# A change to a kernel

A Trainium2 kernel in Tile for eight cores. Each change is traced through the code before it is run; then its result is given, and at the end why.

## The inputs

From the reference program:

~~~python
D_MODEL = 1024
BATCH = 1
SEQ = 256
DEPTH = 2
HEAD_DIM = 64
N_HEADS = D_MODEL // HEAD_DIM
H_DIL = (N_HEADS * 3) // 8
H_FOX = (N_HEADS - H_DIL) // 2
H_SB = N_HEADS - H_DIL - H_FOX
DIL_PATTERNS = ((128, 1), (512, 4), (2048, 16))
BLOCK = 128
D_FF = ((8 * D_MODEL // 3 + 127) // 128) * 128
N_EXPERTS = 8
TOP_K = 2
N_DENSE = (DEPTH + 1) // 2
N_MOE = DEPTH // 2
PROJ_OUT = 3 * D_MODEL + H_FOX
EPS = 1e-6
NEG = -1e30
kernel_name = "hybrid_dilated_fox_stickbreaking_moe_block"
_drawn_inputs = setup_float32
def setup_float32(seed: int = 0) -> dict:
    key = jax.random.key(0)
    ks = jax.random.split(key, 16)
    f32 = jnp.float32
    sd = D_MODEL ** -0.5
    sf = D_FF ** -0.5
    return {
        "x": jax.random.normal(ks[0], (BATCH, SEQ, D_MODEL), f32),
        "mix_norm": 1.0 + 0.05 * jax.random.normal(ks[1], (DEPTH, D_MODEL), f32),
        "w_in": sd * jax.random.normal(ks[2], (DEPTH, D_MODEL, PROJ_OUT), f32),
        "forget_bias": 1.0 + 0.5 * jax.random.normal(ks[3], (DEPTH, H_FOX), f32),
        "head_norm": 1.0 + 0.05 * jax.random.normal(ks[4], (DEPTH, D_MODEL), f32),
        "w_out": sd * jax.random.normal(ks[5], (DEPTH, D_MODEL, D_MODEL), f32),
        "ffn_norm": 1.0 + 0.05 * jax.random.normal(ks[6], (DEPTH, D_MODEL), f32),
        "dense_w_gate": sd * jax.random.normal(ks[7], (N_DENSE, D_MODEL, D_FF), f32),
        "dense_w_up": sd * jax.random.normal(ks[8], (N_DENSE, D_MODEL, D_FF), f32),
        "dense_w_down": sf * jax.random.normal(ks[9], (N_DENSE, D_FF, D_MODEL), f32),
        "router_w": sd * jax.random.normal(ks[10], (N_MOE, D_MODEL, N_EXPERTS), f32),
        "moe_w_gate": sd * jax.random.normal(ks[11], (N_MOE, N_EXPERTS, D_MODEL, D_FF), f32),
        "moe_w_up": sd * jax.random.normal(ks[12], (N_MOE, N_EXPERTS, D_MODEL, D_FF), f32),
        "moe_w_down": sf * jax.random.normal(ks[13], (N_MOE, N_EXPERTS, D_FF, D_MODEL), f32),
        "final_norm": 1.0 + 0.05 * jax.random.normal(ks[14], (D_MODEL,), f32),
    }
def setup_float32(seed=0):
    import zlib
    import numpy as np
    out = dict(_drawn_inputs(seed))
    spreads = {}
    factors = {}
    for name, (base, spread) in spreads.items():
        noise = np.random.default_rng([zlib.crc32(name.encode()), seed]).standard_normal(out[name].shape)
        drawn = base * np.exp(spread * noise) if base else spread * noise
        out[name] = __import__('jax').numpy.asarray(drawn.astype(out[name].dtype))
    for name, factor in factors.items():
        out[name] = (out[name] * factor).astype(out[name].dtype)
    return out
def setup_inputs():
    return {k: jnp.asarray(v).astype(jnp.bfloat16) for k, v in setup_float32(0).items()}
~~~

## The kernel

This version passes the check below. Parts that the changes do not touch are left out, as marked.

~~~python
import numpy as np
import ml_dtypes
import concourse.bass as bass
from concourse import mybir
BF = mybir.dt.bfloat16
F32 = mybir.dt.float32
FH = mybir.dt.float16
DI = mybir.DependencyInfo(mybir.DependencyClass.Sync, mybir.DependencyReason.DATA)
ACT = mybir.ActivationFunctionType
ALU = mybir.AluOpType
AX = mybir.AxisListType
CORES = ("core_a", "core_b", "hbm")
G8 = [list(range(8))]
EPS = 1e-6
NEG = -1e30
CAP = 128
NMASK = 1536
SLOT_B = [8 + (c + 3) % 8 for c in range(8)]
def input_shard_spec():
    return {
        "w_out": (None, None, CORES),
        "dense_w_gate": (None, None, CORES),
        "dense_w_up": (None, None, CORES),
        "dense_w_down": (None, None, CORES),
        "moe_w_gate": (None, CORES, None, None),
        "moe_w_up": (None, CORES, None, None),
        "moe_w_down": (None, CORES, None, None),
    }
def _tables():
    q = np.arange(256)[:, None]
    k = np.arange(256)[None, :]
    d = q - k
    mult = ((d >= 0) & (d <= 128)).astype(np.float64)
    mult += (d >= 0) & (d % 4 == 0)
    mult += (d >= 0) & (d % 16 == 0)
    dil = np.where(mult > 0, np.log(np.maximum(mult, 1.0)), NEG).astype(np.float32)
    causal = np.where(d >= 0, 0.0, NEG).astype(np.float32)
    strict = np.where(d > 0, 0.0, NEG).astype(np.float32)
    def cols(m):
        return np.concatenate([m[:128, :128], m[128:, :]], axis=1)
    def bf(m):
        return m.astype(ml_dtypes.bfloat16)
    masks = np.zeros((8, 128, NMASK), ml_dtypes.bfloat16)
    cst = np.zeros((8, 128, 32), np.float32)
    kk = np.arange(128)[:, None]
    kf = np.arange(128)[None, :]
    for c in range(8):
        sb = 1.0 if c < 5 else 0.0
        a = cols(dil if c < 6 else causal)
        hi = bf(a)
        lo = np.where(a > -1e29, a - hi.astype(np.float32), 0.0)
        masks[c, :, 0:384], masks[c, :, 384:768] = hi, bf(lo)
        masks[c, :, 768:1152] = bf(cols(strict if c < 5 else causal))
        masks[c, :, 1152:1280] = bf(np.full((128, 128), -sb))
        masks[c, :, 1280:1408] = bf(-sb * (kk >= kf))
        masks[c, :, 1408:1472] = 1.0
        masks[c, :, 1472:1536] = 1.0 - sb
        cst[c, :, 0] = np.log(np.expm1(2.0 ** (-8.0 * (c + 1) / 6))) if c < 6 else 0.0
        cst[c, :, 1] = -1e4 if c < 5 else 0.0
        cst[c, 64:, 2] = sb * EPS ** 0.5
        cst[c, :, 3] = 1.0 - sb
# ... lines 62 to 67 left out
    uu[:, 0:128] = np.eye(128)
    uu[:, 128:384] = kk <= np.arange(256)[None, :]
    uu[:, 384:512] = kk <= kf
    uu[:, 512:640] = np.arange(1, 129)[None, :]
    uu[:, 640:768] = ((kk // 64) == (kf // 64)) / 64.0
    return masks, cst, uu
class InOrder:
    def __init__(self, tc, eng):
        self._tc, self._eng = tc, eng
    def __getattr__(self, name):
        f = getattr(self._eng, name)
        def call(*a, **k):
            r = f(*a, **k)
            if hasattr(r, "ins"):
                self._tc.keep_in_program_order(r)
            return r
        return call
def kernel(tc, ins, outs):
    nc = tc.nc
    V, S, T, SP = (InOrder(tc, e) for e in (nc.vector, nc.scalar, nc.tensor, nc.sync))
    P = nc.gpsimd
# ... lines 89 to 95 left out
    with tc.sbuf_pool(name="wt", bufs=1) as W, tc.sbuf_pool(name="act", bufs=1) as A, \
            tc.sbuf_pool(name="tmp", bufs=2) as B, tc.psum_pool(name="ps", bufs=1) as PS:
        def bank(i, shape, dtype=F32, name=None):
            return PS.tile(shape, dtype, tag=f"bank{i}", name=name or f"bank{i}")
        def after(d, anchor):
            if anchor is not None:
                tc.add_manual_dep(d.ins, anchor.ins.name, DI, reason="pace")
            return d
        xin = A.tile([128, 2, 1024], BF, name="xin", tag="g0")
        uu = W.tile([128, 768], BF, name="uu")
        S.dma_start(out=xin[:, 1, :], in_=x[0, 128:256, :])
        wf = [W.tile([128, 8, 5], BF, name=f"wf{l}") for l in range(2)]
        S.dma_start(out=wf[0][:], in_=w_in[0].rearrange("(k p) e -> p k e", p=128)[:, :, 3072:3077])
# ... lines 109 to 111 left out
        ident, U0, U1 = uu[:, 0:128], uu[:, 128:384], uu[:, 384:512]
        iota1, blk = uu[:, 512:640], uu[:, 640:768]
        onescol = uu[:, 256:257]
        offA = pid * 64
        offB = 512 + ((pid + 3) % 8) * 64
        wq, wk, wv, wo = [], [], [], []
        for l in range(2):
            wqk = W.tile([128, 2, 8, 128], BF, name=f"wqk{l}", tag=f"wqk{l}")
            wq.append(wqk[:, 0])
            wk.append(wqk[:, 1])
            wv.append(W.tile([128, 8, 128], BF, name=f"wv{l}"))
            wo.append(W.tile([128, 8, 128], BF, name=f"wo{l}"))
        cst = W.tile([128, 32], F32, name="cst")
        masks = W.tile([128, NMASK], BF, name="masks")
        gv8 = W.tile([8, 128], BF, name="gv8")
        hng = W.tile([128, 2], BF, name="hng")
        def win_loads(l):
            src = w_in[l].rearrange("(k p) e -> p k e", p=128)
            return [(dst[:, :, 64 * s_:64 * s_ + 64], src[:, :, bass.ds(off + j * 1024, 64)])
                    for j, dst in ((2, wv[l]), (1, wk[l]), (0, wq[l])) for s_, off in ((0, offA), (1, offB))]
        def load_wf(l, anchor=None):
            src = w_in[l].rearrange("(k p) e -> p k e", p=128)
            after(SP.dma_start(out=wf[l][:], in_=src[:, :, 3072:3077]), anchor)
        def load_wo(l, anchor=None):
            src = ins["w_out"][l].rearrange("(h p) m -> p h m", p=64)
            after(SP.dma_start(out=wo[l][0:64, :, :], in_=src[:, 0:8, :]), anchor)
            after(SP.dma_start(out=wo[l][64:128, 0:5, :], in_=src[:, 11:16, :]), anchor)
            after(SP.dma_start(out=wo[l][64:128, 5:8, :], in_=src[:, 8:11, :]), anchor)
        SP.dma_start(out=gv8[:], in_=ins["mix_norm"][0].rearrange("(k p) -> k p", p=128))
        for o_, i_ in win_loads(0):
            SP.dma_start(out=o_, in_=i_)
        pidg = P.partition_id()
        offAg = pidg * 64
        offBg = 512 + ((pidg + 3) % 8) * 64
        P.dma_start(out=cst[:], in_=cst_d[bass.ds(pidg, 1), :, :].rearrange("a p f -> (a p) f"))
        fb = W.tile([128, 2, 5], BF, name="fb")
        P.dma_start(out=fb[:], in_=ins["forget_bias"][:, :].partition_broadcast(128))
        SP.dma_start(out=masks[:], in_=masks_d[bass.ds(pid, 1), :, :].rearrange("a p f -> (a p) f"))
        SP.dma_start(out=uu[:, 128:768], in_=uu_d[:, 128:768])
        gown = W.tile([128, 4], BF, name="gown")
# ... lines 152 to 154 left out
        xo = A.tile([128, 2, 128], BF, name="xo")
# ... lines 156 to 159 left out
        wg0 = W.tile([128, 8, 352], BF, name="wg0", tag="wg0")
        wu0 = W.tile([128, 8, 352], BF, name="wu0", tag="wu0")
        wd0 = W.tile([128, 8, 3, 128], BF, name="wd0", tag="wd0")
# ... lines 163 to 166 left out
        rwb = W.tile([128, 8], BF, name="rwb")
        P.dma_start(out=rwb[:], in_=ins["router_w"][0, bass.ds(pidg * 128, 128), :])
        gfin = W.tile([128, 128], BF, name="gfin")
        P.dma_start(out=gfin[:], in_=ins["final_norm"][bass.ds(pidg * 128, 128)].partition_broadcast(128))
        wge = W.tile([128, 8, 2816], BF, name="wge")
        wue = W.tile([128, 8, 2816], BF, name="wue")
        wde_tags = [f"wde{i}" for i in range(7)] + ["wqk0", "wg0", "wu0", "wd0"]
        wde = []
        sg = ins["moe_w_gate"][0, 0].rearrange("(k p) f -> p k f", p=128)
        su = ins["moe_w_up"][0, 0].rearrange("(k p) f -> p k f", p=128)
        sd = ins["moe_w_down"][0, 0].rearrange("(b p) m -> p b m", p=128)
        chunks = []
        for g in range(6):
            f0, f1 = g * 512, min(2816, g * 512 + 512)
            for kh in range(2):
                chunks.append((wge[:, 4 * kh:4 * kh + 4, f0:f1], sg[:, 4 * kh:4 * kh + 4, f0:f1]))
            for kh in range(2):
                chunks.append((wue[:, 4 * kh:4 * kh + 4, f0:f1], su[:, 4 * kh:4 * kh + 4, f0:f1]))
            for b in range(4 * g, min(22, 4 * g + 4), 2):
                chunks.append((b, sd[:, b:b + 2, :]))
        def prefetch(n, anchor=None):
            while n > 0 and chunks:
                dst, src = chunks.pop(0)
                if isinstance(dst, int):
                    wd_t = W.tile([128, 2, 1024], BF, name=f"wde_t{dst // 2}", tag=wde_tags[dst // 2])
                    wde.append(wd_t)
                    dst = wd_t[:]
                if n == 0.5:
                    m = dst.shape[1] // 2
                    chunks.insert(0, (dst[:, m:], src[:, m:]))
                    dst, src = dst[:, 0:m], src[:, 0:m]
                n -= 1
                after(SP.dma_start(out=dst, in_=src), anchor)
        class Exchange:
            def __init__(self, outs_, sems):
                self.cm = tc.collective(replica_groups=G8, shared_outs=[o[:] for o in outs_], sems=sems)
                self.cc, self.n, self.incs = self.cm.__enter__(), 0, []
            def gather(self, out, in_, pat, **kw):
                sem = self.cc.sems[self.n]
                self.n += 1
                k = dict(rearrange=pat) if kw.get("a2a") else dict(repeat=pat)
                inc = self.cc.remote_dma_broadcast_einops(out, in_, remote_sem=sem, **k)
                self.incs.append((sem, inc))
            def wait(self, *tiles):
                for (sem, inc), t_ in zip(self.incs, tiles):
                    self.cc.wait_inc(sem, inc, acquire=[t_[:]])
                self.incs = []
            def close(self):
                self.cm.__exit__(None, None, None)
        prefetch(2)
        ones = W.tile([128, 256], F32, name="ones")
        V.memset(ones[:], 1.0)
        eps_t = W.tile([128, 1], F32, name="eps_t")
        V.memset(eps_t[:], EPS)
        identf = W.tile([128, 128], F32, name="identf")
        identh = W.tile([128, 128], FH, name="identh")
        g32 = W.tile([128, 8], F32, name="g32")
        gown32 = W.tile([128, 3], F32, name="gown32")
        hng32 = W.tile([128, 2], F32, name="hng32")
        wsel = [W.tile([128, 8, 2], BF, name=f"wsel{l}") for l in range(2)]
        wf_s = [W.tile([128, 8, 2], F32, name=f"wfs{l}") for l in range(2)]
        fbs = [W.tile([128, 2], F32, name=f"fbs{l}") for l in range(2)]
        def forget_cols(l):
            for j in range(2):
                sel = cst[:, 16 + 5 * j:21 + 5 * j]
                t5 = B.tile([128, 8, 5], F32, tag="t5", name="t5")
                V.tensor_tensor(t5[:], wf[l][:], sel.unsqueeze(1).to_broadcast([128, 8, 5]), op=ALU.mult)
                V.tensor_reduce(wf_s[l][:, :, j], t5[:], axis=AX.X, op=ALU.add)
                t6 = B.tile([128, 5], F32, tag="t6", name="t6")
                V.tensor_tensor(t6[:], fb[:, l, :], sel, op=ALU.mult)
                V.tensor_reduce(fbs[l][:, j:j + 1], t6[:], axis=AX.X, op=ALU.add)
            V.tensor_tensor(fbs[l][:], fbs[l][:], cst[:, 0:2], op=ALU.add)
            V.tensor_copy(wsel[l][:], wf_s[l][:])
        def warm(n, b=7, src=None):
            ps = bank(b, [128, 512])
            for _ in range(n):
                T.matmul(ps[:], ident, uu[:, 0:512] if src is None else src, start=True, stop=True)
        def rstd(out, ss, scale):
            tmp = B.tile([128, 8], F32, tag="rs", name="rs")
            n = ss.shape[-1]
            S.activation(tmp[:, 0:n], ss, ACT.Ln, bias=eps_t[:], scale=scale)
            S.activation(out, tmp[:, 0:n], ACT.Exp, scale=-0.5)
        def bcast_r(r_tok, ps, name):
            for t in range(2):
                T.matmul(ps[:, t * 128:(t + 1) * 128], r_tok[:, t:t + 1].to_broadcast([128, 128]), identf[:],
                         start=True, stop=True)
            R = A.tile([128, 256], F32, name=name, tag="R")
            V.tensor_copy(R[:], ps[:, 0:256])
            return R
        ss0 = A.tile([128, 2], F32, name="ss0")
        junk = A.tile([128, 1024], BF, name="junk", tag="k2")
        for t in range(2):
            S.activation(junk[:], xin[:, t, :], ACT.Square, accum_out=ss0[:, t:t + 1])
        r0 = A.tile([128, 2], F32, name="r0")
        rstd(r0[:], ss0[:], 1.0 / 1024)
        ghT = A.tile([128, 8, 256], FH, name="ghT0", tag="g1")
# ... lines 263 to 276 left out
        hT = A.tile([128, 256], F32, name="hT_x", tag="hA")
        mA, mL, mB = masks[:, 0:384], masks[:, 384:768], masks[:, 768:1152]
        def mask_z():
            zT = bank(4, [128, 384])
            for b in range(3):
                c_ = slice(b * 128, b * 128 + 128)
                T.matmul(zT[:, c_], mB[:, c_], ident, start=(b == 0), stop=False)
            return zT
# ... lines 285 to 297 left out
        def gh_bufs(name):
            return (A.tile([128, 8, 256], FH, name=f"ghT_{name}", tag=("g0" if name == "f0" else "g4")),
                    A.tile([128, 8, 2], F32, name=f"ssa_{name}"))
        def attention(l, ghT, r_tok, hcur):
# ... lines 302 to 310 left out
            y = A.tile([128, 2, 2], F32, name=f"y{l}", tag="y")
            ym = A.tile([128, 2, 2], F32, name=f"ym{l}", tag="ym")
            lf = A.tile([128, 2, 2], FH, name=f"lf{l}", tag="lf")
            def forget_mm():
                for t in range(2):
                    for k in range(8):
                        T.matmul(pv[:, t, 128:130], ghT[:, k, t * 128:(t + 1) * 128], wsel[l][:, k, :],
                                 start=(k == 0), stop=(k == 7))
            def forget_in():
                for t in range(2):
                    V.scalar_tensor_tensor(y[:, t, :], pv[:, t, 128:130], r_tok[:, t:t + 1], fbs[l][:], op0=ALU.mult, op1=ALU.add)
                V.tensor_scalar(ym[:], y[:], 40.0, None, op0=ALU.min)
            def forget_exp():
                S.activation(ym[:], ym[:], ACT.Exp)
            def forget_ln():
                S.activation(ym[:], ym[:], ACT.Ln, bias=ones[:, 0:1])
                V.tensor_tensor(lf[:], y[:], ym[:], op=ALU.max)
# ... lines 328 to 331 left out
            R = bcast_r(r_tok, bank(0, [128, 256]), f"R{l}")
            if l == 1:
                forget_ln()
            vt = A.tile([128, 2, 128], FH, name=f"v{l}", tag="v")
# ... lines 336 to 344 left out
            kT = A.tile([128, 256], FH, name=f"kT{l}", tag="kT")
            qT = A.tile([128, 256], FH, name=f"qT{l}", tag="qT")
# ... lines 347 to 349 left out
            def q_bias(ps, s_):
                lb = [lf[:, t, s_:s_ + 1].to_broadcast([128, 128]) for t in range(2)]
                T.matmul(ps[:, 0:128], lb[0], U0[:, 0:128], start=False, stop=False)
                T.matmul(ps[:, 128:384], lb[0], U0, start=False, stop=False)
                T.matmul(ps[:, 256:384], lb[1], U1, start=False, stop=False)
            def t_bias(ps, s_):
                lb = [lf[:, t, s_:s_ + 1].to_broadcast([128, 128]) for t in range(2)]
                T.matmul(ps[:, 0:256], U1, lf[:, 0, s_:s_ + 1].to_broadcast([128, 256]), start=False, stop=False)
                T.matmul(ps[:, 256:384], U0[:, 128:256], lb[0], start=False, stop=False)
                T.matmul(ps[:, 256:384], U1, lb[1], start=False, stop=False)
            def t_scores(ps, h, last):
                T.matmul(ps[:, 0:256], kT[h, 0:128], qT[h, :], start=False, stop=False)
                T.matmul(ps[:, 256:384], kT[h, 128:256], qT[h, 128:256], start=False, stop=last)
            def q_scores(ps, h):
                T.matmul(ps[:, 128:384], qT[h, 128:256], kT[h, :], start=False, stop=False)
                T.matmul(ps[:, 0:128], qT[h, 0:128], kT[h, 0:128], start=False, stop=True)
            zc = A.tile([128, 384], F32, name=f"zc{l}", tag="f1")
# ... lines 367 to 376 left out
            if l == 1:
                t_scores(zT, hB, True)
                S.activation(zc[:], zT[:], ACT.Abs)
            q_scores(sA, hA)
# ... lines 381 to 387 left out
            nm = A.tile([128, 4], F32, name=f"nm{l}", tag="nm")
            nh = A.tile([128, 8], BF, name=f"nh{l}", tag="nh")
            def rowmax(s_, ps):
                m_ = nm[:, 2 * s_:2 * s_ + 2]
                V.tensor_reduce(m_[:, 1:2], ps[:, 128:384], axis=AX.X, op=ALU.max, negate=True)
                V.tensor_reduce(m_[:, 0:1], ps[:, 0:128], axis=AX.X, op=ALU.max, negate=True)
                f_ = 1.0 if s_ == 0 else cst[:, 3:4]
                hi, lo = nh[:, 4 * s_:4 * s_ + 2], nh[:, 4 * s_ + 2:4 * s_ + 4]
                V.tensor_scalar(hi, m_, f_, None, op0=ALU.mult)
                V.scalar_tensor_tensor(lo, m_, f_, hi, op0=ALU.mult, op1=ALU.subtract)
            def sub_max(s_, ps, last):
                for part in range(2):
                    n_ = [nh[:, 4 * s_ + 2 * part + t:4 * s_ + 2 * part + t + 1].to_broadcast([128, 128]) for t in range(2)]
                    for b, t in ((0, 0), (1, 1), (2, 1)):
                        T.matmul(ps[:, b * 128:(b + 1) * 128], n_[t], ident, start=False,
                                 stop=(last and part == 1 and b == 2))
            pT = [A.tile([128, 384], FH, name=f"pT{l}{s_}", tag=f"pT{s_}") for s_ in range(2)]
            rowmax(0, sA)
            sub_max(0, aT, True)
            rowmax(1, sB)
            sub_max(1, zF, False)
            S.activation(pT[0][:], aT[:], ACT.Exp)
            sp = A.tile([128, 384], FH, name=f"sp{l}", tag="sp")
            V.scalar_tensor_tensor(sp[:], zT[:], 0.0, zc[:], op0=ALU.max, op1=ALU.add)
            tri, neg = masks[:, 1280:1408], masks[:, 1152:1280]
            po, pden = bank(0, [128, 256]), bank(7, [128, 256])
            def values(s_):
                h = slice(64 * s_, 64 * s_ + 64)
                dn = masks[:, 1408 + 64 * s_:1472 + 64 * s_]
                for ps, l0, l1 in ((pden, dn, dn), (po, vt[:, 0, h], vt[:, 1, h])):
                    T.matmul(ps[h, :], l0, pT[s_][:, 0:256], start=True, stop=False)
                    T.matmul(ps[h, 128:256], l1, pT[s_][:, 256:384], start=False, stop=True)
            T.matmul(zF[:, 128:256], neg, sp[:, 256:384], start=False, stop=False)
            T.matmul(zF[:, 0:256], tri, sp[:, 0:256], start=False, stop=False)
            T.matmul(zF[:, 256:384], tri, sp[:, 256:384], start=False, stop=True)
            S.activation(pT[1][:], zF[:], ACT.Exp)
            values(0)
            values(1)
            sq = A.tile([128, 2, 256], BF, name=f"sqo{l}", tag="shsq2")
            den = A.tile([128, 256], F32, name=f"den{l}", tag="rn")
            V.tensor_scalar(den[:], pden[:], EPS ** 0.5, cst[:, 2:3], op0=ALU.mult, op1=ALU.add)
            S.activation(sq[:, 1, :], po[:], ACT.Square)
            V.tensor_tensor(sq[:, 0, :], den[:], den[:], op=ALU.mult)
            ptot = bank(1, [128, 256])
            T.matmul(ptot[:], blk, sq[:, 1, :], start=True, stop=False)
            T.matmul(ptot[:], blk, sq[:, 0, :], start=False, stop=True)
            rn = A.tile([128, 256], F32, name=f"rn{l}", tag="rn")
            S.activation(rn[:], ptot[:], ACT.Ln)
            S.activation(rn[:], rn[:], ACT.Exp, scale=-0.5)
            oT = A.tile([128, 256], FH, name=f"oT{l}", tag="oT")
# ... lines 438 to 440 left out
            oall = A.tile([128, 8, 256], FH, name=f"oall{l}", tag=("g2" if l == 0 else "g0"))
            if l == 0:
                nxt = gh_bufs("f0")
                ex = Exchange([oall, *nxt], 3)
            else:
                lga = A.tile([128, 8, 18], F32, name="lga")
                tka = A.tile([128, 8, 2, 128], FH, name="tka", tag="g1")
                nxt = (tka, lga)
                ex = Exchange([oall, *nxt], 3)
            ex.gather(oall[:], oT[:], "R p f -> S p R f")
            ex.wait(oall)
            warm(12)
            if l == 0:
                pxo = bank(5, [128, 256], BF)
                for t in range(2):
                    T.transpose(pxo[:, t * 128:(t + 1) * 128], xo[:, t, :], ident)
                V.tensor_copy(hT[:], pxo[:])
                V.tensor_copy(gown32[:], gown[:, 0:3])
                V.tensor_copy(hng32[:, 1:2], hng[:, 1:2])
            hg = scaled(hcur, 1 if l == 0 else 2, f"a{l}")
            ph = bank(1, [128, 256])
            for c in range(8):
                T.matmul(ph[:], wo[l][:, c, :], oall[:, c, :], start=(c == 0), stop=(c == 7))
            return ph, hg, send, ex, nxt
        def scaled(hT, gcol, name):
            hg = A.tile([128, 256], F32, name=f"hg_{name}", tag="R")
            V.tensor_scalar(hg[:], hT[:], gown32[:, gcol:gcol + 1], None, op0=ALU.mult)
            return hg
        def share_h(ps, hT, hg, hnew, gcol, name, ex, bufs):
            gh = A.tile([128, 256], FH, name=f"gh_{name}", tag="sgh")
            V.scalar_tensor_tensor(gh[:], ps[:], gown32[:, gcol:gcol + 1], hg[:], op0=ALU.mult, op1=ALU.add)
            V.tensor_tensor(hnew[:], ps[:], hT[:], op=ALU.add)
            sq = A.tile([128, 256], BF, name=f"hsq_{name}", tag="shsq")
            S.activation(sq[:], hnew[:], ACT.Square)
            warm(4)
            pss = bank(0, [128, 2])
            for t in range(2):
                T.matmul(pss[:, t:t + 1], sq[:, t * 128:(t + 1) * 128], onescol, start=True, stop=True)
            ssl = A.tile([128, 2], F32, name=f"ssl_{name}")
            send = V.tensor_copy(ssl[:], pss[:])
# ... lines 481 to 485 left out
            ss = A.tile([128, 2], F32, name=f"ss_{name}")
            V.tensor_reduce(ss[:], ssa[:].rearrange("p r t -> p t r"), axis=AX.X, op=ALU.add)
            r = A.tile([128, 2], F32, name=f"r_{name}")
            rstd(r[:], ss[:], 1.0 / 1024)
            return ghT, r, send
        ph, hg, send, ex, nxt = attention(0, ghT, r0, hT)
        after(SP.dma_start(out=wd0[0:96, :, 2, :], in_=dsrc[:, 256:352, :].rearrange("c p m -> p c m")), send)
        load_wf(1, send)
        win1 = win_loads(1)
        for o_, i_ in win1[0:1]:
            after(SP.dma_start(out=o_, in_=i_), send)
        h1 = A.tile([128, 256], F32, name="h1", tag="hB")
        uT, r1, send = share_h(ph, hT, hg, h1, 1, "f0", ex, nxt)
        for o_, i_ in win1[1:6]:
            after(SP.dma_start(out=o_, in_=i_), send)
        warm(6)
        S.preload_act_table_set("silu_and_others")
        hids, halls = [], []
        fcols = [slice(0, 256, 2), slice(1, 256, 2), slice(256, 352)]
        for j, m in enumerate((128, 128, 96)):
            pgu = bank(1 + j, [128, 2, 256])
            for k in range(8):
                T.matmul(pgu[0:m, 0, :], wg0[:, k, fcols[j]], uT[:, k, :], start=(k == 0), stop=(k == 7))
            if j == 0:
                R1 = bcast_r(r1, bank(6, [128, 256]), "R_f0")
            for k in range(8):
                T.matmul(pgu[0:m, 1, :], wu0[:, k, fcols[j]], uT[:, k, :], start=(k == 0), stop=(k == 7))
            gs = B.tile([128, 256], F32, name=f"gs{j}", tag="gs")
            us = B.tile([128, 256], F32, name=f"us{j}", tag="us")
            hid = A.tile([128, 256], FH, name=f"hid{j}", tag=f"shid{j}")
            V.tensor_tensor(gs[0:m], pgu[0:m, 0, :], R1[0:m], op=ALU.mult)
            S.activation(gs[0:m], gs[0:m], ACT.Silu)
            V.tensor_tensor(us[0:m], pgu[0:m, 1, :], R1[0:m], op=ALU.mult)
            send = V.tensor_tensor(hid[0:m], gs[0:m], us[0:m], op=ALU.mult)
            hids.append(hid)
            halls.append(A.tile([128, 8, 256], FH, name=f"hall{j}", tag=f"g{j + 1}"))
# ... lines 522 to 529 left out
        rw = W.tile([128, 8], F32, name="rw")
        V.tensor_scalar(rw[:], rwb[:], gown32[:, 2:3], None, op0=ALU.mult)
        warm(2)
        hg = scaled(h1, 0, "d")
        pd = bank(4, [128, 256])
        for j, m in enumerate((128, 128, 96)):
            for c in range(8):
                T.matmul(pd[:], wd0[0:m, c, j, :], halls[j][0:m, c, :], start=(j == 0 and c == 0), stop=(j == 2 and c == 7))
        h2 = A.tile([128, 256], F32, name="h2", tag="hA")
# ... lines 539 to 543 left out
        h3 = A.tile([128, 256], F32, name="h3", tag="hB")
        gh3 = A.tile([128, 256], FH, name="gh3", tag="sgh")
        V.scalar_tensor_tensor(gh3[:], ph[:], gown32[:, 2:3], hg[:], op0=ALU.mult, op1=ALU.add)
        V.tensor_tensor(h3[:], ph[:], h2[:], op=ALU.add)
        sq3 = A.tile([128, 256], BF, name="sq3", tag="shsq")
        S.activation(sq3[:], h3[:], ACT.Square)
        plg = bank(2, [128, 2, 9])
        ptk = bank(7, [128, 2, 128], FH)
        tok = A.tile([128, 2, 128], FH, name="tok", tag="shid2")
        for t in range(2):
            T.transpose(ptk[:, t, :], gh3[:, t * 128:(t + 1) * 128], identh[:])
        for t in range(2):
            T.matmul(plg[:, t, 0:8], h3[:, t * 128:(t + 1) * 128], rw[:], start=True, stop=True)
        for t in range(2):
            T.matmul(plg[:, t, 8:9], sq3[:, t * 128:(t + 1) * 128], onescol, start=True, stop=True)
        V.tensor_copy(tok[:], ptk[:])
        lgl = A.tile([128, 18], F32, name="lgl")
        send = V.tensor_copy(lgl[:], plg[:].rearrange("p t e -> p (t e)"))
        gub = [bank(2 + i, [128, 4, CAP]) for i in range(4)]
        for t_ in gub:
            V.memset(t_[:], 0.0)
        tka, lga = nxt
        ex.gather(tka[:], tok[:], "R p t f -> S p R t f")
        ex.gather(lga[:], lgl[:], "R p f -> S p R f")
        ex.wait(tka, lga)
        ex.close()
        prefetch(100, send)
        warm(8)
        lgs = A.tile([128, 2, 9], F32, name="lgs")
        V.tensor_reduce(lgs[:].rearrange("p t e -> p (t e)"), lga[:].rearrange("p r x -> p x r"), axis=AX.X, op=ALU.add)
        r3 = A.tile([128, 2], F32, name="r3")
        rstd(r3[:], lgs[:, :, 8], 1.0 / 1024)
        top = A.tile([128, 2, 8], F32, name="top")
        lsel = A.tile([128, 2, 8], F32, name="lsel")
        lo = A.tile([128, 2], F32, name="lo")
        V.tensor_tensor(lsel[:], lgs[:, :, 0:8], cst[:, 8:16].unsqueeze(1).to_broadcast([128, 2, 8]), op=ALU.mult)
        V.max(top[:, 0, :], lgs[:, 0, 0:8])
        V.tensor_reduce(lo[:], lsel[:], axis=AX.X, op=ALU.add)
        V.max(top[:, 1, :], lgs[:, 1, 0:8])
        msk = A.tile([128, 2], BF, name="msk")
        V.tensor_tensor(msk[:], lo[:], top[:, :, 1], op=ALU.is_ge)
        mskb = msk
        pcnt = bank(0, [1, 1])
        for t in range(2):
            T.matmul(pcnt[:], mskb[:, t:t + 1], onescol, start=(t == 0), stop=(t == 1))
        ppos = bank(1, [128, 2])
        T.matmul(ppos[:, 0:1], U0[:, 0:128], mskb[:, 0:1], start=True, stop=True)
        T.matmul(ppos[:, 1:2], U0[:, 128:256], mskb[:, 0:1], start=True, stop=False)
        T.matmul(ppos[:, 1:2], U1, mskb[:, 1:2], start=False, stop=True)
        pm = A.tile([128, 2], F32, name="pm")
        dd = A.tile([128, 2, 2], F32, name="dd")
        V.tensor_tensor(dd[:, :, 0], top[:, :, 1], top[:, :, 0], op=ALU.subtract)
        V.tensor_tensor(dd[:, :, 1], lo[:], top[:, :, 0], op=ALU.subtract)
        V.tensor_tensor(dd[:], dd[:], r3[:].unsqueeze(2).to_broadcast([128, 2, 2]), op=ALU.mult)
        S.activation(dd[:], dd[:], ACT.Exp)
        cnt = A.tile([1, 1], mybir.dt.int32, name="cnt")
        V.tensor_scalar(cnt[:], pcnt[:], 1.0, float(CAP), op0=ALU.max, op1=ALU.min)
        S.preload_act_table_set("silu_and_others")
        V.tensor_tensor(pm[:], ppos[:], msk[:], op=ALU.mult)
        oh = A.tile([128, 2, CAP], FH, name="oh", tag="shsq")
        og = A.tile([128, 2, CAP], FH, name="og", tag="shid0")
        for t in range(2):
            V.tensor_scalar(oh[:, t, :], iota1, pm[:, t:t + 1], r3[:, t:t + 1], op0=ALU.is_equal, op1=ALU.mult)
        ug = A.tile([128, 8, CAP], BF, name="ug", tag="k2")
        for qd in range(4):
            pug = bank((1, 0, 6, 7)[qd], [128, 2, CAP])
            for kk in range(2):
                for t in range(2):
                    T.matmul(pug[:, kk, :], tka[:, 2 * qd + kk, t, :], oh[:, t, :], start=(t == 0), stop=(t == 1))
            if qd % 2 == 0:
                V.tensor_copy(ug[:, 2 * qd:2 * qd + 2, :], pug[:])
            else:
                S.copy(ug[:, 2 * qd:2 * qd + 2, :], pug[:])
        n_tok = nc.values_load(cnt[:], engines=[mybir.EngineType.PE], min_val=1, max_val=CAP,
                               skip_runtime_bounds_check_because="the count is clamped")
        ncol = nc.tensor.shape_register(0)
        T.move_shape([ncol], [((1, n_tok),)])
        gate = A.tile([128, 2], F32, name="gate")
        V.tensor_scalar(gate[:], dd[:, :, 0], 1.0, None, op0=ALU.add)
        V.reciprocal(gate[:], gate[:])
        V.tensor_tensor(gate[:], gate[:], dd[:, :, 1], op=ALU.mult)
        for t in range(2):
            V.tensor_scalar(og[:, t, :], iota1, pm[:, t:t + 1], gate[:, t:t + 1], op0=ALU.is_equal, op1=ALU.mult)
        ogT = A.tile([128, 2, 128], FH, name="ogT", tag="shid1")
        py = [bank(6, [128, 512]), bank(7, [128, 512])]
        nblk = 22
        hid_of = {}
        def down_mm(b, hf):
            w = wde[b // 2][:, b % 2, :].rearrange("p (k h f) -> p h k f", h=2, f=64)[:, hf]
            T.matmul(py[hf][:].rearrange("p (k f) -> p k f", f=64), hid_of[b // 4][:, b % 4, :], w,
                     start=(b == 0), stop=(b == nblk - 1))
        def down(g):
            for b in range(4 * g, min(nblk, 4 * g + 4)):
                for hf in range(2):
                    down_mm(b, hf)
        for g in range(6):
            nb = min(nblk, 4 * g + 4) - 4 * g
            pg, pu = gub[2 * (g % 2)], gub[1 + 2 * (g % 2)]
            for w, ps in ((wge, pg), (wue, pu)):
                for b in range(nb):
                    f0 = (4 * g + b) * 128
                    for k in range(8):
                        T.matmul(ps[:, b, :].shape_from_register(ncol), w[:, k, f0:f0 + 128],
                                 ug[:, k, :].shape_from_register(ncol), start=(k == 0), stop=(k == 7))
            sg_t = B.tile([128, 4, CAP], FH, tag="sgt", name="sgt")
            hd = B.tile([128, 4, CAP], FH, tag="hd", name="hd")
            S.activation(sg_t[:, 0:nb, :], pg[:, 0:nb, :], ACT.Silu)
            V.tensor_tensor(hd[:, 0:nb, :], sg_t[:, 0:nb, :], pu[:, 0:nb, :], op=ALU.mult)
            hid_of[g] = hd
            if g == 5:
                S.preload_act_table_set("natural_log_exp_and_others")
            if g == 0:
                pog = bank(0, [128, 2, 128], FH)
                for t in range(2):
                    T.transpose(pog[:, t, :], og[:, t, :], identh[:])
                V.tensor_copy(ogT[:], pog[:])
            if 0 < g < 5:
                down(g - 1)
            if g == 1:
                pf = [bank(hf, [128, 2, 64]) for hf in range(2)]
                for hf in range(2):
                    for t in range(2):
                        T.matmul(pf[hf][:, t, :], h3[:, t * 128:(t + 1) * 128], identf[:, hf * 64:hf * 64 + 64],
                                 start=(t == 0), stop=False)
        fin_ss = A.tile([128, 2, 2], F32, name="fin_ss")
        gfv = gfin[:].rearrange("p (h f) -> p h f", h=2)
        ybs = [A.tile([128, 512], FH, name=f"yb{hf}", tag=("k2" if hf == 0 else "shsq2")) for hf in range(2)]
        yps = [A.tile([128, 8, 2, 64], FH, name=f"yp{hf}", tag=("g0" if hf == 0 else "g4")) for hf in range(2)]
        yrs = [A.tile([128, 8, 2, 64], FH, name=f"yr{hf}", tag=("g1" if hf == 0 else "f1")) for hf in range(2)]
        def scatter(hf):
            for t in range(2):
                pc = bank(2 + 2 * t + hf, [128, 8, 64])
                T.matmul(pc[:].rearrange("p s f -> p (s f)"), ogT[:, t, :], ybs[hf][:], start=True, stop=True)
                (V.tensor_copy if t == 0 else S.copy)(yps[hf][:, :, t, :], pc[:])
        for b in range(16, nblk):
            down_mm(b, 0)
        S.copy(ybs[0][:], py[0][:])
        for b in range(16, nblk - 2):
            down_mm(b, 1)
        scatter(0)
        for b in range(nblk - 2, nblk):
            down_mm(b, 1)
        S.copy(ybs[1][:], py[1][:])
        scatter(1)
        fall = [A.tile([128, 8, 2, 64], FH, name=f"fall{hf}", tag=f"g{2 + hf}") for hf in range(2)]
        fsa = A.tile([128, 8, 4], F32, name="fsa")
        ex = Exchange([*yrs, *fall, fsa], 5)
        for hf in range(2):
            ex.gather(yrs[hf][:], yps[hf][:], "R p S t f -> S p R t f", a2a=True)
        ex.wait(*yrs)
        warm(6, 6)
        fins = []
        for hf in range(2):
            for rr in range(8):
                T.matmul(pf[hf][:], identh[:], yrs[hf][:, rr], start=False, stop=(rr == 7))
            jk = A.tile([128, 2, 64], F32, name=f"jk{hf}", tag="sp")
            fin = A.tile([128, 2, 64], FH, name=f"fin{hf}", tag=f"pT{hf}")
            if hf == 0:
                V.tensor_tensor(fin[:], pf[hf][:], gfv[:, hf].unsqueeze(1).to_broadcast([128, 2, 64]), op=ALU.mult)
            for t in range(2):
                S.activation(jk[:, t, :], pf[hf][:, t, :], ACT.Square, accum_out=fin_ss[:, hf, t:t + 1])
            if hf == 1:
                V.tensor_tensor(fin[:], pf[hf][:], gfv[:, hf].unsqueeze(1).to_broadcast([128, 2, 64]), op=ALU.mult)
            fins.append(fin)
        ex.gather(fall[0][:], fins[0][:], "R p t f -> S p R t f")
        ex.gather(fsa[:], fin_ss[:].rearrange("p h t -> p (h t)"), "R p f -> S p R f")
        ex.gather(fall[1][:], fins[1][:], "R p t f -> S p R t f")
        ex.wait(fall[0], fsa, fall[1])
        ex.close()
        fss = A.tile([128, 2], F32, name="fss")
        V.tensor_reduce(fss[:], fsa[:].rearrange("p r (h t) -> p t r h", h=2), axis=AX.XY, op=ALU.add)
        rf = A.tile([128, 2], F32, name="rf")
        rstd(rf[:], fss[:], 1.0 / 1024)
        ot = A.tile([128, 2, 8, 2, 64], BF, name="ot", tag="g1")
        for hf, t in ((0, 0), (0, 1), (1, 0), (1, 1)):
            src, dst = fall[hf][:, :, t, :], ot[:, t, :, hf, :]
            if (hf, t) == (1, 1):
                S.mul(dst, src, rf[:, t:t + 1])
            else:
                V.tensor_scalar(dst, src, rf[:, t:t + 1], None, op0=ALU.mult)
        for t in range(2):
            (SP, S)[t].dma_start(out=outs[0][0, t * 128:(t + 1) * 128, :], in_=ot[:, t].rearrange("p r h f -> p (r h f)"))
~~~

## The check

Each version is built for the chip and then run in the instruction-level simulator with its race detector on. The run must end, and the outputs must be finite and agree with the reference within bounds. A version can fail by a data race, a semaphore race, a deadlock, NaN or inf, wrong values, a read of memory that it has not written, or a refusal by the build. The simulator fills memory that was never written with NaN and refuses most reads of bytes that still belong to an earlier tile. Tile gives a tile its slot at its first write; tiles of one tag take their slots in the order in which the code first writes them, while other ready work may be reordered; a deadlock over slots is found when the kernel is built.

## Change 1, to the kernel above

~~~diff
--- before.py
+++ after.py
@@ -14,6 +14,7 @@
 EPS = 1e-6
 NEG = -1e30
 CAP = 128
+NBLK = 22
 NMASK = 1536
 SLOT_B = [8 + (c + 3) % 8 for c in range(8)]
 def input_shard_spec():
@@ -596,95 +597,131 @@
         V.tensor_tensor(dd[:, :, 1], lo[:], top[:, :, 0], op=ALU.subtract)
         V.tensor_tensor(dd[:], dd[:], r3[:].unsqueeze(2).to_broadcast([128, 2, 2]), op=ALU.mult)
         S.activation(dd[:], dd[:], ACT.Exp)
-        cnt = A.tile([1, 1], mybir.dt.int32, name="cnt")
-        V.tensor_scalar(cnt[:], pcnt[:], 1.0, float(CAP), op0=ALU.max, op1=ALU.min)
+        cov = A.tile([1, 1], F32, name="cov")
+        cnt = A.tile([1, 3], mybir.dt.int32, name="cnt")
+        V.tensor_copy(cnt[:, 0:1], pcnt[:])
+        V.tensor_scalar(cnt[:, 1:2], pcnt[:], 1.0, float(CAP), op0=ALU.max, op1=ALU.min)
         S.preload_act_table_set("silu_and_others")
         V.tensor_tensor(pm[:], ppos[:], msk[:], op=ALU.mult)
         oh = A.tile([128, 2, CAP], FH, name="oh", tag="shsq")
         og = A.tile([128, 2, CAP], FH, name="og", tag="shid0")
-        for t in range(2):
-            V.tensor_scalar(oh[:, t, :], iota1, pm[:, t:t + 1], r3[:, t:t + 1], op0=ALU.is_equal, op1=ALU.mult)
+        def one_hots(dst, pos, val):
+            for t in range(2):
+                V.tensor_scalar(dst[:, t, :], iota1, pos[:, t:t + 1], val[:, t:t + 1], op0=ALU.is_equal, op1=ALU.mult)
+        one_hots(oh, pm, r3)
+        V.tensor_scalar(cov[:], pcnt[:], -float(CAP), 512.0, op0=ALU.add, op1=ALU.mult)
+        V.tensor_scalar(cnt[:, 2:3], cov[:], 1.0, 512.0, op0=ALU.max, op1=ALU.min)
         ug = A.tile([128, 8, CAP], BF, name="ug", tag="k2")
-        for qd in range(4):
-            pug = bank((1, 0, 6, 7)[qd], [128, 2, CAP])
-            for kk in range(2):
-                for t in range(2):
-                    T.matmul(pug[:, kk, :], tka[:, 2 * qd + kk, t, :], oh[:, t, :], start=(t == 0), stop=(t == 1))
-            if qd % 2 == 0:
-                V.tensor_copy(ug[:, 2 * qd:2 * qd + 2, :], pug[:])
-            else:
-                S.copy(ug[:, 2 * qd:2 * qd + 2, :], pug[:])
-        n_tok = nc.values_load(cnt[:], engines=[mybir.EngineType.PE], min_val=1, max_val=CAP,
-                               skip_runtime_bounds_check_because="the count is clamped")
-        ncol = nc.tensor.shape_register(0)
-        T.move_shape([ncol], [((1, n_tok),)])
+        def gather_tokens(pugs, sel):
+            for qd in range(4):
+                pug = pugs[qd]
+                for kk in range(2):
+                    for t in range(2):
+                        T.matmul(pug[:, kk, :], tka[:, 2 * qd + kk, t, :], sel[:, t, :], start=(t == 0), stop=(t == 1))
+                (V.tensor_copy if qd % 2 == 0 else S.copy)(ug[:, 2 * qd:2 * qd + 2, :], pug[:, 0:2, :])
+        def gates(dst):
+            V.tensor_scalar(dst[:], dd[:, :, 0], 1.0, None, op0=ALU.add)
+            V.reciprocal(dst[:], dst[:])
+            V.tensor_tensor(dst[:], dst[:], dd[:, :, 1], op=ALU.mult)
+        sgs = [B.tile([128, 4, CAP], FH, tag="sgt", name=f"sgt{i}") for i in range(2)]
+        hds = [B.tile([128, 4, CAP], FH, tag="hd", name=f"hd{i}") for i in range(2)]
+        def load_count(i, engines, lo, hi):
+            return nc.values_load(cnt[:, i:i + 1], engines=engines, min_val=lo, max_val=hi,
+                                  skip_runtime_bounds_check_because="a count of the 256 tokens, or clamped")
+        def proj(g, w, ps, ncol=None):
+            for b in range(min(NBLK, 4 * g + 4) - 4 * g):
+                f0 = (4 * g + b) * 128
+                for k in range(8):
+                    o_, i_ = ps[:, b, :], ug[:, k, :]
+                    if ncol is not None:
+                        o_, i_ = o_.shape_from_register(ncol), i_.shape_from_register(ncol)
+                    T.matmul(o_, w[:, k, f0:f0 + 128], i_, start=(k == 0), stop=(k == 7))
+        def silu(g):
+            nb = min(NBLK, 4 * g + 4) - 4 * g
+            S.activation(sgs[g % 2][:, 0:nb, :], gub[2 * (g % 2)][:, 0:nb, :], ACT.Silu)
+        def gated(g):
+            nb = min(NBLK, 4 * g + 4) - 4 * g
+            V.tensor_tensor(hds[g % 2][:, 0:nb, :], sgs[g % 2][:, 0:nb, :], gub[1 + 2 * (g % 2)][:, 0:nb, :], op=ALU.mult)
+        def down_mm(py, b, hf):
+            w = wde[b // 2][:, b % 2, :].rearrange("p (k h f) -> p h k f", h=2, f=64)[:, hf]
+            T.matmul(py[hf][:].rearrange("p (k f) -> p k f", f=64), hds[b // 4 % 2][:, b % 4, :], w,
+                     start=(b == 0), stop=(b == NBLK - 1))
+        def down(py, g):
+            for b in range(4 * g, min(NBLK, 4 * g + 4)):
+                for hf in range(2):
+                    down_mm(py, b, hf)
+        yov = [A.tile([128, 512], BF, name=f"yov{hf}", tag=f"yov{hf}") for hf in range(2)]
+        ogT2 = A.tile([128, 2, 128], BF, name="ogT2", tag="ogT2")
+        for t_ in (*yov, ogT2):
+            P.memset(t_[:], 0.0)
+        pyo = [bank(6, [128, 512]), bank(7, [128, 512])]
+        pos2 = A.tile([128, 2], F32, name="pos2")
+        gate2 = A.tile([128, 2], F32, name="gate2")
+        oh2 = A.tile([128, 2, CAP], FH, name="oh2", tag="oh2")
+        og2 = A.tile([128, 2, CAP], FH, name="og2", tag="og2")
+        n_all = load_count(0, mybir.ALL_ENGINES, 0, 256)
+        with tc.If(n_all > CAP, preferred_fallthrough_block=False):
+            V.tensor_scalar(pos2[:], pm[:], -float(CAP), None, op0=ALU.add)
+            one_hots(oh2, pos2, r3)
+            gates(gate2)
+            one_hots(og2, pos2, gate2)
+            gather_tokens(gub, oh2)
+            for g in range(6):
+                proj(g, wge, gub[2 * (g % 2)])
+                silu(g)
+                proj(g, wue, gub[1 + 2 * (g % 2)])
+                gated(g)
+                down(pyo, g)
+            for hf in range(2):
+                S.copy(yov[hf][:], pyo[hf][:])
+            for t in range(2):
+                T.matmul(gub[0][:, t, :], og2[:, t, :], identh[:], start=(t == 0), stop=(t == 1))
+            V.tensor_copy(ogT2[:], gub[0][:, 0:2, :])
+        gather_tokens([bank(i, [128, 2, CAP]) for i in (1, 0, 6, 7)], oh)
+        ncol, nov = nc.tensor.shape_register(0), nc.tensor.shape_register(1)
+        T.move_shape([ncol], [((1, load_count(1, [mybir.EngineType.PE], 1, CAP)),)])
         gate = A.tile([128, 2], F32, name="gate")
-        V.tensor_scalar(gate[:], dd[:, :, 0], 1.0, None, op0=ALU.add)
-        V.reciprocal(gate[:], gate[:])
-        V.tensor_tensor(gate[:], gate[:], dd[:, :, 1], op=ALU.mult)
-        for t in range(2):
-            V.tensor_scalar(og[:, t, :], iota1, pm[:, t:t + 1], gate[:, t:t + 1], op0=ALU.is_equal, op1=ALU.mult)
+        gates(gate)
+        one_hots(og, pm, gate)
         ogT = A.tile([128, 2, 128], FH, name="ogT", tag="shid1")
         py = [bank(6, [128, 512]), bank(7, [128, 512])]
-        nblk = 22
-        hid_of = {}
-        def down_mm(b, hf):
-            w = wde[b // 2][:, b % 2, :].rearrange("p (k h f) -> p h k f", h=2, f=64)[:, hf]
-            T.matmul(py[hf][:].rearrange("p (k f) -> p k f", f=64), hid_of[b // 4][:, b % 4, :], w,
-                     start=(b == 0), stop=(b == nblk - 1))
-        def down(g):
-            for b in range(4 * g, min(nblk, 4 * g + 4)):
-                for hf in range(2):
-                    down_mm(b, hf)
+        fin_ss = A.tile([128, 2, 2], F32, name="fin_ss")
+        gfv = gfin[:].rearrange("p (h f) -> p h f", h=2)
+        ybs = [A.tile([128, 512], FH, name=f"yb{hf}", tag=("k2" if hf == 0 else "shsq2")) for hf in range(2)]
+        yps = [A.tile([128, 8, 2, 64], FH, name=f"yp{hf}", tag=("g0" if hf == 0 else "g4")) for hf in range(2)]
+        yrs = [A.tile([128, 8, 2, 64], FH, name=f"yr{hf}", tag=("g1" if hf == 0 else "f1")) for hf in range(2)]
         for g in range(6):
-            nb = min(nblk, 4 * g + 4) - 4 * g
-            pg, pu = gub[2 * (g % 2)], gub[1 + 2 * (g % 2)]
-            for w, ps in ((wge, pg), (wue, pu)):
-                for b in range(nb):
-                    f0 = (4 * g + b) * 128
-                    for k in range(8):
-                        T.matmul(ps[:, b, :].shape_from_register(ncol), w[:, k, f0:f0 + 128],
-                                 ug[:, k, :].shape_from_register(ncol), start=(k == 0), stop=(k == 7))
-            sg_t = B.tile([128, 4, CAP], FH, tag="sgt", name="sgt")
-            hd = B.tile([128, 4, CAP], FH, tag="hd", name="hd")
-            S.activation(sg_t[:, 0:nb, :], pg[:, 0:nb, :], ACT.Silu)
-            V.tensor_tensor(hd[:, 0:nb, :], sg_t[:, 0:nb, :], pu[:, 0:nb, :], op=ALU.mult)
-            hid_of[g] = hd
+            proj(g, wge, gub[2 * (g % 2)], ncol)
+            silu(g)
             if g == 5:
                 S.preload_act_table_set("natural_log_exp_and_others")
+                down(py, 4)
+            proj(g, wue, gub[1 + 2 * (g % 2)], ncol)
+            gated(g)
             if g == 0:
                 pog = bank(0, [128, 2, 128], FH)
                 for t in range(2):
                     T.transpose(pog[:, t, :], og[:, t, :], identh[:])
                 V.tensor_copy(ogT[:], pog[:])
+                T.move_shape([nov], [((1, load_count(2, [mybir.EngineType.PE], 1, 512)),)])
             if 0 < g < 5:
-                down(g - 1)
+                down(py, g - 1)
             if g == 1:
                 pf = [bank(hf, [128, 2, 64]) for hf in range(2)]
                 for hf in range(2):
                     for t in range(2):
                         T.matmul(pf[hf][:, t, :], h3[:, t * 128:(t + 1) * 128], identf[:, hf * 64:hf * 64 + 64],
                                  start=(t == 0), stop=False)
-        fin_ss = A.tile([128, 2, 2], F32, name="fin_ss")
-        gfv = gfin[:].rearrange("p (h f) -> p h f", h=2)
-        ybs = [A.tile([128, 512], FH, name=f"yb{hf}", tag=("k2" if hf == 0 else "shsq2")) for hf in range(2)]
-        yps = [A.tile([128, 8, 2, 64], FH, name=f"yp{hf}", tag=("g0" if hf == 0 else "g4")) for hf in range(2)]
-        yrs = [A.tile([128, 8, 2, 64], FH, name=f"yr{hf}", tag=("g1" if hf == 0 else "f1")) for hf in range(2)]
-        def scatter(hf):
+        for hf in range(2):
+            for b in range(20, NBLK):
+                down_mm(py, b, hf)
+            (S.copy if hf == 0 else V.tensor_copy)(ybs[hf][:], py[hf][:])
+        for hf in range(2):
             for t in range(2):
-                pc = bank(2 + 2 * t + hf, [128, 8, 64])
-                T.matmul(pc[:].rearrange("p s f -> p (s f)"), ogT[:, t, :], ybs[hf][:], start=True, stop=True)
-                (V.tensor_copy if t == 0 else S.copy)(yps[hf][:, :, t, :], pc[:])
-        for b in range(16, nblk):
-            down_mm(b, 0)
-        S.copy(ybs[0][:], py[0][:])
-        for b in range(16, nblk - 2):
-            down_mm(b, 1)
-        scatter(0)
-        for b in range(nblk - 2, nblk):
-            down_mm(b, 1)
-        S.copy(ybs[1][:], py[1][:])
-        scatter(1)
+                pc = gub[2 * t + hf][:].rearrange("p s f -> p (s f)")
+                T.matmul(pc, ogT[:, t, :], ybs[hf][:], start=True, stop=False)
+                T.matmul(pc.shape_from_register(nov), ogT2[:, t, :], yov[hf][:].shape_from_register(nov), start=False, stop=True)
+                (V.tensor_copy if t == 0 else S.copy)(yps[hf][:, :, t, :], pc.rearrange("p (s f) -> p s f", f=64))
         fall = [A.tile([128, 8, 2, 64], FH, name=f"fall{hf}", tag=f"g{2 + hf}") for hf in range(2)]
         fsa = A.tile([128, 8, 4], F32, name="fsa")
         ex = Exchange([*yrs, *fall, fsa], 5)
~~~

### Trace

**Step 1. The diff, hunk by hunk.**
- `NBLK = 22` becomes a module constant in place of `nblk`.
- `cnt` grows to `[1, 3]` int32, and `cov` `[1, 1]` F32 is added.
- `one_hots`, `gather_tokens`, `gates`, `load_count`, `proj`, `silu` and `gated` become helpers; `down_mm` and `down` now take `py`.
- `sgs` and `hds` are two fixed tiles each in tags `sgt` and `hd`, in place of six rotating ones.
- New SBUF: `yov` (2 tiles), `ogT2`, `oh2`, `og2`, `pos2`, `gate2`. New PSUM tiles `pyo` go in banks 6 and 7.
- `tc.If(n_all > CAP)` holds an overflow pass over `ug`, `gub`, `sgs`, `hds`, `pyo`, `yov` and `ogT2`.
- The main loop runs silu before the up projection and moves `down(py, 4)` into g = 5. The tail's order changes.
- Scatter writes `gub` (banks 2 to 5) and adds a matmul of `nov` columns.

**Step 2. Counts.** `V.tensor_copy(cnt[:, 0:1], pcnt[:])` holds n, and `cnt[:, 1:2]` holds n clamped to 1..128. `cov` is (n − 128)·512, and `cnt[:, 2:3]` clamps it to 1..512. For n = 64 it is −32768, giving 1; for n = 128 it is 0, giving 1; for n = 129 it is 512. So `nov` is 1 without overflow and 512 with it. All three columns are written before the first `load_count`. Each instruction takes at most one PSUM input, and the new writes go to SBUF, so the operands are legal for VectorE.

**Step 3. Are the bytes read after a skipped branch written?** The tail reads `ogT2` and `yov`. `for t_ in (*yov, ogT2): P.memset(t_[:], 0.0)` writes all three before the If. GpSimd writes SBUF here, which is allowed. `pyo`, `oh2`, `og2`, `pos2` and `gate2` are read only inside the branch. `ug`, `sgs` and `hds` are written again outside before being read there. The skipped path meets no unwritten byte; its one extra column is 0·0.

**Step 4. The branch by hand.** `pos2 = pm − 128`: token 129 gets 1, an unselected token gets −128 and matches nothing. `gather_tokens(gub, oh2)` fills `[:, 0:2, :]` of four banks, and each kk pair starts after the preceding pair has finished. `ug` is copied out before `proj(0)` overwrites bank 2, a dependency on the same tiles.

For g = 0, `hds[0]` is written and `down(pyo, 0)` reads it at once; g = 1 uses `hds[1]`. At g = 5, blocks 20 and 21 read `hds[1][:, 0]` and `[:, 1]`, since 20 // 4 % 2 = 1. `pyo` starts at b = 0 and stops at b = 21 in its own banks.

The transpose by matmul into `gub[0][:, t, :]` uses `start=(t == 0)`. Its t = 1 columns are other columns whose bits the first start cleared, so they are overwritten. The Trainium skill's PSUM page gives exactly that rule: the first flag clears the bank's bits, and a later matmul overwrites where a bit is clear.

**Step 5. Does the branch spoil the zeros in `gub`?** The main loop writes only `ncol` columns per block, and silu reads all 128. If the branch ran, n > 128, so `ncol` = 128 and every column read is rewritten. If it did not, the memset zeros stand beyond `ncol`, and nothing before the scatter writes there. Closed by the clamp of `cnt[:, 1:2]`.

**Step 6. Main loop and two fixed `hds`.** g = 0 writes `hds[0]`. g = 1 writes `hds[1]`, then `down(py, 0)` reads `hds[0]`. g = 2 rewrites `hds[0]` after that read in the code. g = 4 writes `hds[0]`, then `down(py, 3)` reads `hds[1]`. g = 5 runs `down(py, 4)` from `hds[0]`, then `gated(5)` writes `hds[1]`. The tail takes blocks 20 and 21 for each half. So all 22 blocks enter each half once, with start at 0 and stop at 21. `silu(5)` precedes the load of the ln/exp set; the remaining ScalarE copies were already run under that set.

**Step 7. Slots and banks.** In bank 6 the order of first writes is `pyo[0]`, `pug`, `py[0]`, the final `warm(6, 6)`. In bank 7 it is `pyo[1]`, `pug`, `py[1]`, after the earlier `warm(8)`. Each earlier tile's last reader comes before the next tile's first write in the code: `S.copy(yov...)` for `pyo`, and the `ug` copies for `pug`. The branch uses banks 2 to 7 only and leaves banks 0 and 1, which `pcnt` and `ppos` took, alone. `k2` passes from `junk` to `ug` to `ybs[0]`, and `ug`'s last read is the g = 5 up projection. No tile waits on one that needs a later instruction.

**Step 8. Scatter.** `pc` is `gub[2 * t + hf]`, four different banks 2 to 5. `gub[2]` and `gub[3]` were last read by `silu(5)` and `gated(5)`, before `ybs` can exist. The first matmul covers 512 columns with start; the second adds `nov` columns where bits are set. At `nov` = 1 the other 511 columns carry no stop. Does that matter? The PSUM page says the last flag has no observable effect on hardware. Operand types match within each matmul: fp16 with fp16, bf16 with bf16. `pc` and `yov` are two-dimensional with one stepped free dimension, matching `((1, n),)`. `nov` is set at g = 0, ahead of use.

**Step 9. Space.** Growth per partition: `yov` 2·1024, `ogT2`, `oh2` and `og2` 3·512, three small tiles 96, total 3680 bytes. The printed tiles, padded to 32 bytes:
- weights pool: 90112 for `wge` and `wue`, 28672 for `wde0` to `wde6`, 16384 for `wqk`, `wv` and `wo`, 17408 for `wg0`, `wu0` and `wd0`, and 7776 for the rest, so 160352;
- activations pool: 20480 for `g0` to `g4` and 18368 for the rest, so 38848;
- temporaries: 8640.

That is 207840, and 211520 with the growth. The SBUF page's usable figure is about 208 KiB, leaving about 1,300. Tiles in left-out lines are not counted, so this is tight but not shown to overflow.

**Step 10. Control flow.** `n_all` is loaded on all engines, and the branch contains no DMA or collective. `ex.close()` precedes it, and with no send inside it neither side makes an increment that another core waits for. Instructions in the block are scheduled as one unit, and `prefetch(100, send)` is issued before it. The silu set is loaded before the branch, and nothing inside needs another set, since `gates` and `one_hots` run on VectorE.

**Step 11. Weighing.** No fault follows from the printed lines. The riskiest new access is the tail's read of `yov` and `ogT2` after a skipped branch, closed by `P.memset(t_[:], 0.0)`. The remaining doubts are the SBUF margin and how the builder treats tiles first written inside the If. The forecast is that the version passes.

Verdict before the run: it passes the check (chance of passing: 75 in 100).

### Result

The version passed the check.

## Why change 1 passed

A near version deadlocked:

~~~text
concourse.bass_interp.DeadlockException: Deadlock detected!
Tile yr0_1503 (needed by I-1947, InstRemoteDMABroadcastHostgenTriggerAnt from kernel.py::204) is waiting for a slot of tag 'g1' of pool 'act' (bufs=1); all of that tag's slots are held by tka_851.
Tile bank0_1458 (needed by I-1466, InstMatmult from kernel.py::81) is waiting for a slot of tag 'bank0' (without tag= or offset=, a tile's tag is its name) of pool 'ps' (bufs=1); all of that tag's slots are held by bank0_968.
If the tiles on a line above must be live at the same time, raise bufs= for their tag or give some of them another tag.
[cut]
~~~

From that version to this one:

~~~diff
--- before.py
+++ after.py
@@ -610,4 +610,6 @@
                 V.tensor_scalar(dst[:, t, :], iota1, pos[:, t:t + 1], val[:, t:t + 1], op0=ALU.is_equal, op1=ALU.mult)
         one_hots(oh, pm, r3)
+        V.tensor_scalar(cov[:], pcnt[:], -float(CAP), 512.0, op0=ALU.add, op1=ALU.mult)
+        V.tensor_scalar(cnt[:, 2:3], cov[:], 1.0, 512.0, op0=ALU.max, op1=ALU.min)
         ug = A.tile([128, 8, CAP], BF, name="ug", tag="k2")
         def gather_tokens(pugs, sel):
@@ -679,6 +681,4 @@
         ncol, nov = nc.tensor.shape_register(0), nc.tensor.shape_register(1)
         T.move_shape([ncol], [((1, load_count(1, [mybir.EngineType.PE], 1, CAP)),)])
-        V.tensor_scalar(cov[:], pcnt[:], -float(CAP), 512.0, op0=ALU.add, op1=ALU.mult)
-        V.tensor_scalar(cnt[:, 2:3], cov[:], 1.0, 512.0, op0=ALU.max, op1=ALU.min)
         gate = A.tile([128, 2], F32, name="gate")
         gates(gate)
@@ -720,6 +720,6 @@
             for t in range(2):
                 pc = gub[2 * t + hf][:].rearrange("p s f -> p (s f)")
-                T.matmul(pc.shape_from_register(nov), ogT2[:, t, :], yov[hf][:].shape_from_register(nov), start=True, stop=False)
-                T.matmul(pc, ogT[:, t, :], ybs[hf][:], start=False, stop=True)
+                T.matmul(pc, ogT[:, t, :], ybs[hf][:], start=True, stop=False)
+                T.matmul(pc.shape_from_register(nov), ogT2[:, t, :], yov[hf][:].shape_from_register(nov), start=False, stop=True)
                 (V.tensor_copy if t == 0 else S.copy)(yps[hf][:, :, t, :], pc.rearrange("p (s f) -> p s f", f=64))
         fall = [A.tile([128, 8, 2, 64], FH, name=f"fall{hf}", tag=f"g{2 + hf}") for hf in range(2)]
~~~

The place nearest to breaking is bank 0, whose tag has one slot. `pcnt = bank(0, [1, 1])` holds it until its last read; the main `gather_tokens` then takes the bank for its second tile (qd = 1). In this version all three VectorE reads of `pcnt`, `V.tensor_scalar(cov[:], pcnt[:], ...)` the last, stand before either gather, so the slot comes free.

The near version read `pcnt` for `cov` after that gather. The message says bank0_1458, needed by the matmul I-1466, waits for a slot held by bank0_968. Both numbers lie between tka_851 and yr0_1503, and between those two tiles the printed code makes only two tiles in bank 0: `pcnt`, then the qd = 1 `pug`. The diff's other hunk only swaps two matmuls in banks 2 to 5, so it does not touch this slot.

`InOrder` closes the cycle. The `cov` read follows VectorE's copy of qd = 2. That copy needs bank 6's matmuls, which follow qd = 1's matmuls on TensorE. Those wait for `pcnt` to be released by the `cov` read. The 'g1' line is likely a consequence: `tka` is held because the gather never finishes reading it.

The deciding rule comes from the code and the message: with one slot per tag, a held tile's last read must not be ordered behind work that needs the next tile's first write. A deadlock over slots is found when the kernel is built, before any simulated run.

On a chip. No chip run of this version is shown, and a pass in the simulator leaves that open.

The trace in hindsight. The decisive fact is that the `cov` read precedes the gather. Step 2 places it only "before the first `load_count`", and step 7 closes with "No tile waits on one that needs a later instruction", which is true here. But step 7 follows banks 6 and 7 and notes only that the branch leaves banks 0 and 1 alone; it never follows `pcnt` to `pug` in bank 0, where the near version stopped. Its reasons are therefore partial. The 3680, 207840 and 211520 bytes recount. The pass settles step 9's SBUF margin, despite left-out tiles, and step 11's doubt about tiles first written inside the If.

To carry over. When a change adds a later read of a tile in a one-slot tag, find that tag's next tile and check that the read is not queued, through in-order engines, behind work needing the new tile's first write.
